# A change to a kernel

A Trainium2 kernel in raw Bass. Each change is traced through the code before it is run; then its result is given, and at the end why.

## The inputs

From the reference program:

~~~python
D_MODEL = 2048
BATCH = 1
SEQ = 256
DEPTH = 1
DEC_BATCH = 8
DEC_SEQ = 1
PAST_LEN = 2048
PAGE_SIZE = 128
GLA_HEADS = 4
GLA_DK = (D_MODEL // 2) // GLA_HEADS
GLA_DV = D_MODEL // GLA_HEADS
GLA_RANK = 16
GLA_TAU = 16
GLA_CHUNK = 64
CONV_DIM = D_MODEL
CONV_WIDTH = 3
PEER_HEADS = 8
N_KEYS = 128
N_EXPERTS = N_KEYS * N_KEYS
PEER_TOPK = 16
DQ_HALF = 128
PEER_BLOCK = 128
EPS = 1e-6
W_IN_WIDTHS = (GLA_HEADS * GLA_DK, GLA_HEADS * GLA_DK, GLA_HEADS * GLA_DV, GLA_HEADS * GLA_DV,
               GLA_RANK, CONV_DIM, CONV_DIM, CONV_DIM, D_MODEL, D_MODEL)
D_IN = sum(W_IN_WIDTHS)
kernel_name = "gla_shortconv_peer_hybrid_step"
_drawn_inputs = setup_inputs
def setup_inputs(seed: int = 0) -> dict:
    key = jax.random.key(seed)
    ks = jax.random.split(key, 20)
    nrm = jax.random.normal
    f32 = jnp.float32
    return {
        "x_prompt": nrm(ks[0], (BATCH, SEQ, D_MODEL), f32),
        "x_sample": nrm(ks[1], (DEC_BATCH, DEC_SEQ, D_MODEL), f32),
        "state_gla": 0.5 * nrm(ks[2], (DEPTH, DEC_BATCH, GLA_HEADS, GLA_DK, GLA_DV), f32),
        "state_conv": nrm(ks[3], (DEPTH, DEC_BATCH, CONV_WIDTH - 1, CONV_DIM), f32),
        "norm1_g": 1.0 + 0.02 * nrm(ks[4], (DEPTH, D_MODEL), f32),
        "w_in": nrm(ks[5], (DEPTH, D_MODEL, D_IN), f32) * D_MODEL ** -0.5,
        "w_alpha_up": nrm(ks[6], (DEPTH, GLA_RANK, GLA_HEADS * GLA_DK), f32) * GLA_RANK ** -0.5,
        "b_alpha": 1.0 + 0.1 * nrm(ks[7], (DEPTH, GLA_HEADS * GLA_DK), f32),
        "gla_norm_g": 1.0 + 0.02 * nrm(ks[8], (DEPTH, GLA_HEADS * GLA_DV), f32),
        "conv_w": nrm(ks[9], (DEPTH, CONV_WIDTH, CONV_DIM), f32) * CONV_WIDTH ** -0.5,
        "conv_b": 0.02 * nrm(ks[10], (DEPTH, CONV_DIM), f32),
        "w_out": nrm(ks[11], (DEPTH, D_MODEL, D_MODEL), f32) * D_MODEL ** -0.5,
        "norm2_g": 1.0 + 0.02 * nrm(ks[12], (DEPTH, D_MODEL), f32),
        "w_query": nrm(ks[13], (DEPTH, D_MODEL, PEER_HEADS * 2 * DQ_HALF), f32) * D_MODEL ** -0.5,
        "sub_keys": nrm(ks[14], (DEPTH, 2, N_KEYS, DQ_HALF), f32) * DQ_HALF ** -0.5,
        "expert_u": nrm(ks[15], (DEPTH, N_EXPERTS, D_MODEL), f32) * D_MODEL ** -0.5,
        "expert_v": 0.1 * nrm(ks[16], (DEPTH, N_EXPERTS, D_MODEL), f32),
        "norm_f_g": 1.0 + 0.02 * nrm(ks[17], (D_MODEL,), f32),
    }
def setup_inputs(seed=0):
    import zlib
    import numpy as np
    out = dict(_drawn_inputs(seed))
    spreads = {}
    factors = {'gla_norm_g': 8.0, 'conv_b': 5.646, 'norm2_g': 8.0, 'norm_f_g': 2.823}
    for name, (base, spread) in spreads.items():
        noise = np.random.default_rng([zlib.crc32(name.encode()), seed]).standard_normal(out[name].shape)
        drawn = base * np.exp(spread * noise) if base else spread * noise
        out[name] = __import__('jax').numpy.asarray(drawn.astype(out[name].dtype))
    for name, factor in factors.items():
        out[name] = (out[name] * factor).astype(out[name].dtype)
    return out
~~~

## The kernel

This version passes the check below. Parts that the changes do not touch are left out, as marked.

~~~python
from contextlib import ExitStack
import concourse.bass as bass
from concourse import mybir
F32 = mybir.dt.float32
F32R = mybir.dt.float32r
U32 = mybir.dt.uint32
ALU = mybir.AluOpType
ACT = mybir.ActivationFunctionType
AX_X = mybir.AxisListType.X
P = 128
EPS = 1e-6
CHUNK = 128
TAU = 16.0
ONE = 1
NEG_BIG = -3.0e38
def hybrid_step(nc, x_prompt, x_sample, state_gla, state_conv, norm1_g, w_in, w_alpha_up, b_alpha,
                gla_norm_g, conv_w, conv_b, w_out, norm2_g, w_query, sub_keys, expert_u, expert_v,
                norm_f_g, y_prompt, y_sample, gla_prompt, conv_prompt, gla_sample, conv_sample):
    D = x_prompt.shape[2]
    TP, TS = x_prompt.shape[1], x_sample.shape[0]
    T = TP + TS
    KT = D // P
    H, DK, DV = state_gla.shape[2:]
    KD = DK // P
    HV = DV // P
    RANK = w_alpha_up.shape[1]
    NKEY = sub_keys.shape[2]
    PH, TOPK = 8, 16
    assert T == 2 * P + TS and KD == 2 and HV == 4 and TS * TOPK == P and NKEY == P
# ... lines 30 to 33 left out
    COL_CB = COL_ALR + RANK
    COL_CC, COL_CX, COL_GA, COL_GB = (COL_CB + D * j for j in (1, 2, 3, 4))
    SIX = (COL_R, COL_GA, COL_CB, COL_CC, COL_CX, COL_GB)
    B_Q, B_K, B_V, B_SIX = 1, 1 + H * KD, 1 + 2 * H * KD, 1 + 2 * H * KD + KT
    SIX_PER_HEAD = 2 * 6 * 2
    B_OUT = B_SIX + H * SIX_PER_HEAD
# ... lines 40 to 47 stand in the diff
        n = min(max(n0 + 1 - B_V, 0), KT)
        for b in range(min(max(n0 + 1 - B_SIX, 0), H * SIX_PER_HEAD)):
            n += (b // 2) % 6 not in (2, 3)
        return n + max(n0 + 1 - B_OUT, 0)
    x_p = x_prompt.rearrange("b (t p) d -> p (b t) d", p=P)
    x_s = x_sample.rearrange("b s d -> (b s) d")
    win = w_in.rearrange("o (k p) n -> p (o k) n", p=P)
# ... lines 55 to 61 left out
    with ExitStack() as ctx:
        top = (nc.sbuf_base + 63) // 64 * 64
        where = [top]
        def sb_at(name, shape, dt, at):
            return nc.alloc_sbuf_tensor_at(name, shape, dt, offset=at)
        def room(nbytes):
            at = where[0]
# ... lines 69 to 71 left out
        def size(shape):
            n = 4
            for s in shape[1:]:
                n *= s
            return n
        def sb(name, shape, dt=F32):
            return sb_at(name, shape, dt, room(size(shape)))
        def sem(name):
            return ctx.enter_context(nc.semaphore(name))
        ident = sb("ident", [P, P])
        causal = sb("causal", [P, P])
        eye8 = sb("eye8", [P, TS, TS])
        gather8 = sb("gather8", [P, TS])
        same_h = sb("same_h", [P, PH])
        own16 = sb("own16", [P, TOPK])
        iota16 = sb("iota16", [P, TOPK])
        pcol = sb("pcol", [P, 120])
        keysT = sb("keysT", [P, 2, NKEY])
        ssq = sb("ssq", [P, 3])
        mean_sq = sb("mean_sq", [P, 3])
# ... lines 92 to 97 stand in the diff
        act_lo = sb("act_lo", [P, KT, T], F32R)
        at_raw = where[0]
        raw = [sb(f"raw{s}", [P, KT, P]) for s in range(4)]
        at_w = where[0]
        w_hi = [sb(f"w_hi{s}", [P, KT, P], F32R) for s in range(2)]
        w_lo = [sb(f"w_lo{s}", [P, KT, P], F32R) for s in range(2)]
        at_qk = room(4 * KT * T)
        qk = sb_at("qk", [P, KT, T], F32, at_qk)
        mT = sb_at("mT", [P, KT, T], F32, at_qk)
        at_la = room(4 * H * KD * T)
        la = sb_at("la", [P, H * KD, T], F32, at_la)
        at_tok = room(4 * 3 * D)
        x_tok = sb_at("x_tok", [P, 3, D], F32, at_tok)
        v_tok = sb_at("v_tok", [P, 3, D], F32, at_tok)
        x2_tok = sb_at("x2_tok", [P, 3, D], F32, at_tok)
        at_head = where[0]
# ... lines 114 to 118 left out
        S = sb("S", [P, KD, DV])
        o_sb = sb("o_sb", [P, DV])
        la_tmp = sb_at("la_tmp", [P, H * KD, T], F32, at_head)
        assert where[0] >= at_head + 2048 + size([P, D]) and where[0] >= at_head + size([P, H * KD, T])
# ... lines 123 to 125 left out
        convT = sb("convT", [P, KT, 2 * TS])
        at_flat = where[0]
        oT = sb("oT", [P, HV, T])
        gss = sb("gss", [P, 8])
        N_S = 8
# ... lines 131 to 141 stand in the diff
        at_gate = where[0]
        gate = sb("gate", [P, HV, T])
        yb = sb("yb", [P, HV, T])
        u_last = sb("u_last", [P, 2 + TS, KT])
# ... lines 146 to 153 stand in the diff
        ACC, MISC, OB, KV0, KV1, OS = 0, 2, 3, 4, 5, 6
        xn_tok = sb_at("xn_tok", [P, 3, D], F32, at_qk)
        x2_junk = sb_at("x2_junk", [P, D], F32, at_act)
        assert at_qk + size([P, 3, D]) + size([P, P]) <= at_tok
        where[0] = at_head + 2112
        h2T = sb("h2T", [P, KT, T])
        at_h2T = at_head + 2112
        spread = sb("spread", [P, P])
        same_j = sb_at("same_j", [P, P], F32, at_qk + size([P, 3, D]))
        q_s = sb("q_s", [P, 2, PH, TS])
        sc = sb("sc", [P, 2, PH, 2, NKEY])
# ... lines 165 to 235 left out
        consts = sem("consts")
        x_in = [sem(f"x_in{t}") for t in range(3)]
        par_in = sem("par_in")
        conv_in = sem("conv_in")
        keys_in = sem("keys_in")
        wau_in = sem("wau_in")
        par_T = sem("par_T")
        par_ready = sem("par_ready")
        raw_in = [sem(f"raw_in{s}") for s in range(4)]
        hi_done = sem("hi_done")
        lo_done = sem("lo_done")
        mm_done = sem("mm_done")
        acc_read = sem("acc_read")
        post_done = sem("post_done")
        ss_done = sem("ss_done")
        ms_done = sem("ms_done")
# ... lines 252 to 258 stand in the diff
        tr_done = sem("tr_done")
        ah_done = sem("ah_done")
        al_done = sem("al_done")
        la_mm = sem("la_mm")
        la_ev = sem("la_ev")
# ... lines 264 to 336 left out
        from_one = (head_done, post_done, decayed, o_mm, o_tr, u_out, os_mm, attn_mm,
# ... lines 338 to 357 left out
        def q_buf(j):
            s = int(Q_SLOTS[j][1])
            return raw[s] if Q_SLOTS[j][0] == "r" else xslot[s]
        def q_landed(j):
            s = int(Q_SLOTS[j][1])
            if Q_SLOTS[j][0] == "r":
                return raw_in[s], 16 * (last_raw(s) // 4 + Q_NTH[j] + 2)
# ... lines 365 to 383 stand in the diff
                for j in range(4):
                    load(4 + j, win[:, :, bass.ds((3 + j) * P + i * (4 * P), P)], i, 4)
            load(B_SIX - 1, win[:, :, (B_SIX - 2) * P:(B_SIX - 1) * P])
            with sp.Fori(0, H) as i:
                for b in range(SIX_PER_HEAD):
                    cg, t, half = b // 12, (b // 2) % 6, b % 2
                    load(B_SIX + b, win[:, :, bass.ds(SIX[t] + (2 * cg + half) * P + i * DV, P)], i, 24)
            for j in range(KT):
                if j == 4:
                    sp.wait_ge(mm_done, B_OUT + 1)
                load(B_OUT + j, wout[:, :, j * P:(j + 1) * P])
            sp.wait_ge(cleared, 1)
            sp.wait_ge(x2_in, 32)
            sp.dma_start(g_row[:], norm2_g.partition_broadcast(P).rearrange("p o d -> p (o d)")).then_inc(row_in, 16)
            sp.wait_ge(al_done, 2 * KT)
            for j in range(2 * PH):
                s = int(Q_SLOTS[j][1])
                if Q_LAST[j] is not None:
                    sp.wait_ge(mm_done, B_QRY + Q_LAST[j] + 1)
                elif Q_SLOTS[j][0] == "r":
                    sp.wait_ge(lo_done, last_raw(s) + 1)
                sp.dma_start(q_buf(j)[:], wqry[:, :, j * P:(j + 1) * P]).then_inc(q_landed(j)[0], 16)
            sp.wait_ge(mm_done, B_END)
            sp.dma_start(gf_row[:], norm_f_g.partition_broadcast(P)).then_inc(row_in, 16)
            for nth, t in enumerate(ORDER):
                sp.wait_ge(y_ready, nth + 1)
                out, src = ((y_prompt.rearrange("b (t p) d -> p (b t) d", p=P)[:, t, :], y_tok[:, t, :]) if t < 2
                            else (y_sample.rearrange("b s d -> (b s) d"), y_tok[0:TS, 2, :]))
                sp.dma_start(out, src).then_inc(y_out, 16)
            sp.wait_ge(conv_copy, 16)
            sp.wait_ge(y_out, 48)
        @block.gpsimd
        def _(pool):
            g = nc.gpsimd
            n = 0
            def made(ins):
                nonlocal n
                n += 1
                ins.then_inc(consts, 1)
            def ones_where(out, pattern, base, mult, first=None):
                made(g.memset(out, 0.0))
                pool.wait_ge(consts, n)
# ... lines 426 to 431 stand in the diff
            made(g.affine_select(out=causal[:], in_=causal[:], compare_op=ALU.is_ge, fill=0.0, base=0,
                                 pattern=[[1, P]], channel_multiplier=-1))
            def sample_rows(m, pat, mult, width):
                made(g.memset(m[:], 1.0))
                pool.wait_ge(consts, n)
                made(g.affine_select(out=m[:], in_=m[:], compare_op=ALU.is_ge, fill=0.0, base=0,
                                     pattern=[[pat, width]], channel_multiplier=mult))
                pool.wait_ge(consts, n)
                made(g.affine_select(out=m[:], in_=m[:], compare_op=ALU.is_ge, fill=0.0, base=TOPK - 1,
                                     pattern=[[-pat, width]], channel_multiplier=-mult))
            sample_rows(gather8, -TOPK, 1, TS)
            made(g.memset(own16[:], 0.0))
            for j in range(TS):
                pool.wait_ge(consts, n)
                made(g.affine_select(out=own16[:], in_=own16[:], compare_op=ALU.not_equal, fill=1.0,
                                     base=-TOPK * j, pattern=[[-1, TOPK]], channel_multiplier=1))
            made(g.memset(same_h[:], 1.0))
            pool.wait_ge(consts, n)
            made(g.affine_select(out=same_h[:], in_=same_h[:], compare_op=ALU.is_ge, fill=0.0, base=0,
                                 pattern=[[-TS, PH]], channel_multiplier=1))
            pool.wait_ge(consts, n)
            made(g.affine_select(out=same_h[:], in_=same_h[:], compare_op=ALU.is_ge, fill=0.0, base=TS - 1,
                                 pattern=[[TS, PH]], channel_multiplier=-1))
# ... lines 455 to 460 stand in the diff
                i, r = n // 2, n % 2
                g.dma_start(v_row[x][:], v_dram[2 * x + r:2 * x + r + 1, i * DV:(i + 1) * DV].partition_broadcast(P)
                            .rearrange("p o v -> p (o v)")).then_inc(v_in[x], 16)
            def load_s(n):
                j, k = s_pair(n % M)
# ... lines 466 to 485 left out
            g.dma_start(x2_tok[:, 0:2, :], x_p).then_inc(x2_in, 16)
            g.dma_start(x2_tok[0:TS, 2, :], x_s).then_inc(x2_in, 16)
# ... lines 488 to 490 left out
            for h in range(PH):
                pool.wait_ge(consts, n)
                made(g.affine_select(out=same_j[:].rearrange("p (j r) -> p j r", j=TS),
                                     in_=same_j[:].rearrange("p (j r) -> p j r", j=TS),
                                     compare_op=ALU.not_equal, fill=1.0, base=-TS * h,
                                     pattern=[[-1, TS], [0, TOPK]], channel_multiplier=1))
# ... lines 497 to 526 left out
        def _(act):
            a = nc.scalar
            def hi(n0, i=0, L=0):
                if n0 == B_OUT:
                    act.sem_inc(hi_done, 1)
                    return
                s = raw_slot(n0)[0]
                act.wait_ge(raw_in[s], raw_loads(n0, i, L))
# ... lines 535 to 578 stand in the diff
                    a.activation(la_tmp[:], la[:], ACT.Abs).then_inc(la_step, 1)
                if step == 1:
                    act.wait_ge(la_step, 1)
                    a.activation(la_tmp[:], la_tmp[:], ACT.Exp, scale=-1.0).then_inc(la_step, 1)
                if step == 2:
                    act.wait_ge(la_step, 2)
                    a.activation(la_tmp[:], la_tmp[:], ACT.Ln, bias=1.0).then_inc(la_step, 1)
            def qkv_block(n0, i, L, out):
                act.wait_ge(mm_done, n0 + 1 + i * L)
                if n0 + 2 < B_QRY:
                    hi(n0 + 2, i, L)
                evac_wait(n0, i, L)
                a.activation(out, bank[ACC + n0 % 2][:, 0:T], ACT.Copy).then_inc(acc_read, 1)
# ... lines 592 to 597 stand in the diff
            with act.Fori(0, 4) as i:
                for b in range(4):
                    qkv_block(B_V + b, i, 4, stage[(B_V + b) % 2][:])
            act.wait_ge(la_ready, 1)
            act.wait_ge(la_step, 5)
            a.activation(cols[:, :, 6:8], cols[:, :, 4:6], ACT.Exp).then_inc(la_ready, 1)
            a.activation(decS[:], la[:, :, TP:T], ACT.Exp, scale=1.0 / TAU).then_inc(la_ready, 1)
            def chunk_exps(i, c):
# ... lines 606 to 612 left out
                a.activation(dq0[:], bt, ACT.Exp, scale=1.0 / TAU).then_inc(exps, 1)
# ... lines 614 to 621 left out
            def out_scale(i, c):
# ... lines 623 to 626 left out
                a.activation(o_sb[:], src[:], ACT.Copy, scale=gss[:, 4:5]).then_inc(o_ready, 1)
            def out_turned(i, c):
# ... lines 629 to 631 left out
                if c < 2:
                    a.activation(oT[:, :, c * P:(c + 1) * P], bank[KV1][:].rearrange("p (b t) -> p b t", b=HV),
                                 ACT.Copy).then_inc(oT_ready, 1)
                else:
                    a.activation(oT[:, :, TP:T].rearrange("p b (g r) -> p b g r", r=2),
                                 bank[OB][:].rearrange("p (b g x) -> p b g x", b=HV, x=32)[:, :, :, 0:2],
                                 ACT.Copy).then_inc(oT_ready, 1)
            for i in range(H):
                for b in range(SIX_PER_HEAD):
                    n0 = B_SIX + i * SIX_PER_HEAD + b
                    cg, t, half = b // 12, (b // 2) % 6, b % 2
                    src = bank[ACC + n0 % 2][:, 0:T]
                    act.wait_ge(mm_done, n0 + 1)
# ... lines 645 to 649 left out
                    if t == 0:
                        act.wait_ge(post_done, ONE + posts(n0 - 2))
                        a.activation(tR[half][:], src, ACT.Copy)
                        a.activation(tA[half][:], src, ACT.Sigmoid).then_inc(acc_read, 1)
                    elif t == 1:
                        a.activation(gate[:, q, :], src, ACT.Sigmoid).then_inc(acc_read, 1)
# ... lines 656 to 670 left out
                    if b in S_BLOCK:
# ... lines 672 to 676 left out
                        a.activation(kv_at(m)[:], v_row[m % 4][:], ACT.Copy,
                                     scale=qk[:, H * KD + i * KD + k, TP + j:TP + j + 1]).then_inc(kv_ready, 1)
# ... lines 679 to 694 left out
            def h2_part(k):
                act.wait_ge(h2_turned, k + 1)
                a.activation(h2T[:, k, :], bank[4 + k % 4][:, 0:T], ACT.Copy,
                             scale=pcol[:, 80 + KT + k:81 + KT + k]).then_inc(h2T_ready, 1)
# ... lines 699 to 725 left out
            def query_out(n0):
                half, h = (n0 - B_QRY) % 2, (n0 - B_QRY) // 2
# ... lines 728 to 731 left out
            def scores_out(n0):
                half, h = (n0 - B_QRY) % 2, (n0 - B_QRY) // 2
# ... lines 734 to 745 left out
            def y_norm(t):
# ... lines 747 to 753 left out
                a.activation(root[0:q, t:t + 1], mean_sq[0:q, t:t + 1], ACT.Sqrt).then_inc(y_root, 1)
            n_diag = 0
            query_head(0)
            act.wait_ge(rs_done, 2)
# ... lines 758 to 763 left out
            for b in range(1, N_BLK + 1):
# ... lines 765 to 771 left out
                for s in range(TOPK):
# ... lines 773 to 777 left out
                    a.activation(diag[n_diag % N_DIAG][:], ident[:], ACT.Copy,
                                 scale=w_all[:, col:col + 1]).then_inc(diag_ready, 1)
                    n_diag += 1
                if b == S_U + 1:
                    act.wait_ge(ws_ready, 1)
                    for s in range(PH):
                        a.activation(diag_s[s][:], gather8[:], ACT.Copy, scale=w_s[:, s:s + 1]).then_inc(diag_s_ready, 1)
# ... lines 785 to 789 left out
                if b == 6:
                    for j in range(4):
                        act.wait_ge(rep_mm, j + 1)
                        a.activation(xs_rep[:, j * 512:(j + 1) * 512], bank[j][:], ACT.Copy).then_inc(rep_ready, 1)
# ... lines 794 to 803 left out
        def _(dve):
            v = nc.vector
            count = [0]
            def lo(n0, i=0, L=0):
                if n0 == B_OUT:
                    dve.sem_inc(lo_done, 1)
                    return
                s = raw_slot(n0)[0]
                dve.wait_ge(hi_done, n0 + 1 + i * L)
# ... lines 813 to 848 stand in the diff
            v.memset(q_sel[:], 0.0).then_inc(chain, 1)
# ... lines 850 to 858 stand in the diff
                v.tensor_scalar(la[:, m, :], bank[2 + m % 6][:, 0:T],
                                pcol[:, 80 + 2 * KT + m:81 + 2 * KT + m], None, ALU.add).then_inc(la_ev, 1)
            for b in range(3):
                lo(B_Q + b + 2)
            dve.wait_ge(la_step, 3)
            v.scalar_tensor_tensor(out=la[:], in0=la[:], scalar=0.0, in1=la_tmp[:], op0=ALU.min,
                                   op1=ALU.subtract).then_inc(la_step, 1)
# ... lines 866 to 868 left out
            for m in range(H * KD):
                if m == H * KD // 2:
                    lo(B_Q + 5)
                for c in range(2):
                    run = la[:, m, c * P:(c + 1) * P]
                    v.tensor_tensor_scan(run, attn[:], run, 0.0, ALU.mult, ALU.add).then_inc(chain, 1)
# ... lines 875 to 881 left out
            dve.sem_inc(la_ready, 1)
# ... lines 883 to 895 left out
            def head_step(i, b, link):
                n0 = B_SIX + i * SIX_PER_HEAD + b
                cg, t, half = b // 12, (b // 2) % 6, b % 2
# ... lines 899 to 901 left out
                dve.wait_ge(acc_read, ONE + n0 + 1)
                dve.wait_ge(post_done, ONE + posts(n0 - 1))
                up = u_pad[half]
                if t == 0:
                    v.tensor_tensor(tR[half][:], tR[half][:], tA[half][:], ALU.mult).then_inc(post_done, 1)
                elif t == 1:
                    v.scalar_tensor_tensor(out=gate[:, q, :], in0=gate[:, q, :], scalar=par(q),
                                           in1=tR[half][:], op0=ALU.mult, op1=ALU.mult).then_inc(post_done, 1)
                elif t == 4:
# ... lines 911 to 915 left out
                    dve.sem_inc(u_ready, 1)
# ... lines 917 to 974 left out
            for i in range(H):
                links = [0]
                base = N0 + 1 + 2 * H * KD
# ... lines 978 to 1052 left out
            def pick(r, rows):
                shape = [rows, TOPK, TOPK]
# ... lines 1055 to 1117 left out
            def y_add(t):
# ... lines 1119 to 1122 left out
                for j in range(4):
                    part = y_tok[0:q, t, j * 512:(j + 1) * 512]
# ... lines 1125 to 1139 left out
            R = PH * TS
# ... lines 1141 to 1168 left out
            v.tensor_copy(pick_j[0:TS], ident[0:TS, 0:TS].unsqueeze(1).broadcast_to([TS, PH, TS])).then_inc(pick_ready, 1)
            dve.wait_ge(row_in, 16)
            dve.wait_ge(mm_done, B_QRY + 1)
# ... lines 1172 to 1176 left out
            for b in range(N_BLK + 1):
                for s in range(TOPK):
# ... lines 1179 to 1204 left out
                    if b == ROWS and s in (9, 12):
                        if s == 9:
                            dve.wait_ge(mm_done, B_END)
# ... lines 1208 to 1222 left out
            y_scale(1)
        @block.tensor
        def _(pe):
            mm = nc.tensor.matmul
            tr = nc.tensor.transpose
# ... lines 1228 to 1250 stand in the diff
                    mm(bank[7][:, 0:P], ident[:], ident[:], start=True, stop=True)
            def project(n0, i=0, L=0, parts_from=None):
                pe.wait_ge(lo_done, n0 + 1 + i * L)
                if n0:
                    pe.wait_ge(acc_read, ONE + n0 - 1 + i * L)
                out = bank[ACC + n0 % 2][:, 0:T]
                for k in range(KT):
                    hi_, lo_ = w_hi[n0 % 2][:, k, :], w_lo[n0 % 2][:, k, :]
                    if parts_from is not None and k % 2 == 0:
                        pe.wait_ge(al_done, parts_from + k + 2)
                    mm(out, hi_, act_hi[:, k, :], start=(k == 0), stop=False)
                    mm(out, hi_, act_lo[:, k, :], start=False, stop=False)
                    ins = mm(out, lo_, act_hi[:, k, :], start=False, stop=(k == KT - 1))
                ins.then_inc(mm_done, 1)
            def to_tokens(n0, i=0, L=0):
                pe.wait_ge(acc_read, ONE + n0 + 1 + i * L)
                pe.wait_ge(post_done, ONE + posts(n0 - 2) + i * L)
                b = bank[MISC + n0 % 2]
                st = stage[n0 % 2]
                for t in range(2):
                    tr(b[:, t * P:(t + 1) * P], st[:, t * P:(t + 1) * P], ident[:])
# ... lines 1272 to 1308 stand in the diff
                for b in range(4):
                    project(B_Q + 4 + b, i, 4)
            pe.wait_ge(la_ev, H * KD)
            project(B_V)
            for i in range(3):
                for b in range(4):
                    project(B_V + b + 1, i, 4)
                    to_tokens(B_V + b, i, 4)
            for b in range(KT - 4, KT):
                if b + 1 < KT:
                    project(B_V + b + 1)
# ... lines 1320 to 1379 left out
            def turn_u():
                pe.wait_ge(u_read, H * HV)
                tr(bank[7][0:2 * KT, 0:P], u_last[:, 0:2, :].rearrange("p r q -> p (r q)"), ident[:])
                tr(bank[7][:, P:2 * P], u_last[:, 2:2 + TS, :].rearrange("p j q -> p (j q)"), ident[:]).then_inc(u_tr, 1)
# ... lines 1384 to 1401 left out
            def query(n0, ks):
                j = n0 - B_QRY
                if 0 in ks:
                    landed_, count = q_landed(j)
                    pe.wait_ge(landed_, count)
                    pe.wait_ge(acc_read, ONE + n0 - 1)
# ... lines 1408 to 1412 left out
                if KT - 1 in ks:
                    ins.then_inc(mm_done, 1)
            def scores(n0):
                j = n0 - B_QRY
                pe.wait_ge(acc_read, ONE + n0 + 1)
# ... lines 1418 to 1425 left out
            def weigh(b, s, nth, first, final):
# ... lines 1427 to 1429 left out
                for j in range(4):
                    ins = mm(bank[sum_bank(t) + j][:], diag[nth % N_DIAG][:], ring[k][:, j * 512:(j + 1) * 512],
                             start=first, stop=final)
                ins.then_inc(pe_used, 1)
            def weigh_s(s):
                k = ring_slot(VS_, 0, s)
                if s == 0:
                    pe.wait_ge(diag_s_ready, PH)
                    pe.wait_ge(y_sum, 4)
                pe.wait_ge(ring_in[k], landed(VS_, 0, s))
                for j in range(4):
                    ins = mm(bank[sum_bank(2) + j][0:TS, :], diag_s[s][:], ring[k][:, j * 512:(j + 1) * 512],
# ... lines 1442 to 1447 stand in the diff
            query(B_QRY, range(6, 12))
            turn_h2(KT - 1)
            query(B_QRY, range(12, KT))
            query(B_QRY + 1, every_k)
            scores(B_QRY)
            scores(B_QRY + 1)
            for h in range(1, 5):
                for half in range(2):
                    query(B_QRY + 2 * h + half, every_k)
                for half in range(2):
                    scores(B_QRY + 2 * h + half)
            R = PH * TS
            nth = 0
            for b in range(1, N_BLK + 1):
                for s in range(TOPK):
                    if on_pe(b - 1, s):
# ... lines 1464 to 1469 left out
                        if final:
                            pe.wait_ge(pe_used, eaten(V_, b - 1, s))
                            pe.sem_inc(sum_ready, 1)
                    if b == S_V and s % 2:
                        weigh_s(s // 2)
                        if s // 2 == PH - 1:
                            pe.wait_ge(pe_used, eaten(VS_, 0, PH - 1))
                            pe.sem_inc(sum_ready, 1)
                    for m, h in enumerate(QUERIES.get(b, ())):
                        if s % 2 == 0 and 8 * m <= s < 8 * m + 8:
                            half, part = s % 8 // 4, s % 4 // 2
# ... lines 1481 to 1484 left out
                    if b == 6 and s == 4:
                        pe.wait_ge(h2_ready, 3)
                        pe.wait_ge(consts, N_CONSTS + N_LATE_CONSTS)
                        pe.wait_ge(acc_read, ONE + B_END)
# ... lines 1489 to 1507 left out
_INS = ["x_prompt", "x_sample", "state_gla", "state_conv", "norm1_g", "w_in", "w_alpha_up", "b_alpha",
        "gla_norm_g", "conv_w", "conv_b", "w_out", "norm2_g", "w_query", "sub_keys", "expert_u", "expert_v",
        "norm_f_g"]
def kernel(**inputs):
# ... lines 1512 to 1520 left out
    xp, xs, sg, sc = (inputs[n].shape for n in _INS[:4])
    outs = [xp, xs, (sg[0], xp[0], *sg[2:]), (sc[0], xp[0], *sc[2:]), sg, sc]
    for n, shape in enumerate(outs):
# ... lines 1524 to 1527 left out
~~~

## The check

Each version is built for the chip and then run in the instruction-level simulator with its race detector on. The run must end, and the outputs must be finite and agree with the reference within bounds. A version can fail by a data race, a semaphore race, a deadlock, NaN or inf, wrong values, a read of memory that it has not written, or a refusal by the build. The simulator fills memory that was never written with NaN and refuses most reads of bytes that still belong to an earlier tile.

## Change 1, to the kernel above

~~~diff
--- before.py
+++ after.py
@@ -40,8 +40,9 @@
     B_QRY = B_OUT + KT
     B_END = B_QRY + 2 * PH
     N_PAR = 6
-    WARM = (12, 14)
-    N_CONSTS, N_LATE_CONSTS = 22, 12
+    WARM = (16, 16, 4)
+    STRIP = 32
+    N_CONSTS, N_LATE_CONSTS = 25, 12
     N_LINKS = 17
     POSTS = 2 * 4 * 2
     def posts(n0):
@@ -92,6 +93,8 @@
         root = sb("root", [P, 3])
         rstd = sb("rstd", [P, 3])
         xs_part = sb("xs_part", [P, 2])
+        ssq_b = sb("ssq_b", [P, 1])
+        mean_b = sb("mean_b", [P, 1])
         keep = where[0]
         at_act = where[0]
         act_hi = sb("act_hi", [P, KT, T], F32R)
@@ -131,11 +134,12 @@
         at_ring = room(N_S * 4 * DV)
         s_ring = [sb_at(f"s_ring{s}", [P, DV], F32, at_ring + 4 * s * DV) for s in range(N_S)]
         sq_junk = [sb_at(f"sq_junk{t}", [P, D], F32, at_ring + t * size([P, D])) for t in range(2)]
-        xs_flat = sb_at("xs_flat", [P, P], F32, at_flat)
-        xs_junk = sb_at("xs_junk", [P, P], F32, at_flat + size([P, P]))
+        xs_flat, xs_junk, xs_n, same_s, xs_g = (sb_at(name, [P, P], F32, at_flat + n * size([P, P])) for n, name in
+                                                enumerate(("xs_flat", "xs_junk", "xs_n", "same_s", "xs_g")))
         q_sel = sb("q_sel", [P, KD, TS, 32])
         v_row = [sb_at(f"v_row{s}", [P, DV], F32, at_tok + 2 * size([P, D]) + s * size([P, DV])) for s in range(4)]
         kv_even = sb("kv_even", [P, DV])
+        at_tA = where[0]
         tA = [sb(f"tA{s}", [P, T]) for s in range(2)]
         tR = [sb(f"tR{s}", [P, T]) for s in range(2)]
         u_pad = [sb(f"u_pad{s}", [P, 2 + T]) for s in range(2)]
@@ -146,8 +150,8 @@
         u_rows = sb("u_rows", [P, 2, P])
         wau = sb_at("wau", [P, H * DK], F32, at_gate)
         prow = sb_at("prow", [P, P], F32, at_head)
-        krow = sb_at("krow", [P, 2, P], F32, at_head + 512)
-        crow = sb_at("crow", [P, D], F32, at_head + 2048)
+        krow = sb_at("krow", [P, 2, P], F32, at_tA)
+        crow = sb_at("crow", [P, 2, P], F32, at_tA + size([P, T]))
         alr = sb_at("alr", [P, T], F32, at_gate + size([P, HV, T]))
         stage = [sb_at(f"stage{s}", [P, T], F32, at_head + 1056 * s) for s in range(2)]
         bank = [ctx.enter_context(nc.psum_tensor(f"bank{b}", [P, 512], F32)) for b in range(8)]
@@ -252,7 +256,16 @@
         xs_in = sem("xs_in")
         xs_ss = sem("xs_ss")
         xs_mm = sem("xs_mm")
+        xs_scaled = sem("xs_scaled")
+        xs_tr = sem("xs_tr")
+        xs_up = sem("xs_up")
+        xs_hi = sem("xs_hi")
+        xs_lo = sem("xs_lo")
         x1_ss = sem("x1_ss")
+        xp_done = sem("xp_done")
+        hi_half = sem("hi_half")
+        lo_half = sem("lo_half")
+        wau_clear = sem("wau_clear")
         rt_done = sem("rt_done")
         rs_done = sem("rs_done")
         xn_done = sem("xn_done")
@@ -365,19 +378,27 @@
             return xslot_in[s], 16 * (Q_NTH[j] + 1)
         @block.sync
         def _(sp):
-            for counter in from_one:
-                sp.sem_inc(counter, ONE)
-            for t in range(2):
-                sp.dma_start(x_tok[:, t, :], x_p[:, t, :]).then_inc(x_in[t], 16)
-            sp.dma_start(x_tok[0:TS, 2, :], x_s).then_inc(x_in[2], 16)
+            sp.dma_start(x_tok[:, 0, :], x_p[:, 0, :]).then_inc(x_in[0], 16)
+            for half in range(2):
+                part = slice(half * (D // 2), (half + 1) * (D // 2))
+                sp.dma_start(x_tok[:, 1, part], x_p[:, 1, part]).then_inc(x_in[1 + half], 16)
             def load(n0, src, i=0, L=0):
                 s = raw_slot(n0)[0]
                 if n0 >= 4:
                     sp.wait_ge(lo_done, n0 - 3 + i * L)
                 sp.dma_start(raw[s][:], src).then_inc(raw_in[s], 16)
             load(0, win[:, :, COL_ALR:COL_ALR + P])
-            for n in (1, 2, 3):
+            for counter in from_one:
+                sp.sem_inc(counter, ONE)
+            load(1, win[:, :, 0:P])
+            sp.wait_ge(wau_clear, 1)
+            for x in range(4):
+                sp.dma_start(wau[STRIP * x:STRIP * x + RANK, :], w_alpha_up.rearrange("o r n -> (o r) n")).then_inc(wau_in, 16)
+            for n in (2, 3):
                 load(n, win[:, :, (n - 1) * P:n * P])
+            sp.dma_start(krow[:], sub_keys.rearrange("o s n d -> n (o s) d")).then_inc(keys_in, 16)
+            sp.dma_start(crow[:], state_conv.rearrange("o j s (q c) -> (o j s q) c", c=P)
+                         .rearrange("(h p) c -> p h c", p=P)).then_inc(conv_in, 16)
             sp.dma_start(conv_sample.rearrange("o j s d -> (o j) s d")[:, 0, :],
                          state_conv.rearrange("o j s d -> (o j) s d")[:, 1, :]).then_inc(conv_copy, 16)
             with sp.Fori(0, 7) as i:
@@ -426,6 +447,12 @@
                 made(g.affine_select(out=out, in_=out, compare_op=ALU.not_equal, fill=1.0, base=base,
                                      pattern=pattern, channel_multiplier=mult))
             ones_where(ident[:], [[-1, P]], 0, 1)
+            same = same_s[:].rearrange("p (s c) -> p s c", s=TS)
+            made(g.memset(same_s[:], 1.0))
+            for sign, base in ((-1, 0), (1, KT - 1)):
+                pool.wait_ge(consts, n)
+                made(g.affine_select(out=same, in_=same, compare_op=ALU.is_ge, fill=0.0, base=base,
+                                     pattern=[[sign * KT, TS], [0, KT]], channel_multiplier=-sign))
             ones_where(eye8[:], [[1, TS], [-1, TS]], 0, 0)
             made(g.memset(causal[:], 1.0))
             pool.wait_ge(consts, n)
@@ -455,6 +482,12 @@
             made(g.iota(iota16[:], pattern=[[1, TOPK]], base=0, channel_multiplier=0,
                         allow_small_or_imprecise_dtypes=True))
             assert n == N_CONSTS, n
+            pool.wait_ge(rs_done, 1)
+            for part in (2, 3):
+                cols_ = slice(part * 512, (part + 1) * 512)
+                for t in range(2):
+                    g.tensor_scalar(x_tok[:, t, cols_], x_tok[:, t, cols_], rstd[:, t:t + 1], None,
+                                    ALU.mult).then_inc(xp_done, 1)
             pool.wait_ge(post_done, ONE + KT)
             g.dma_start(v_dram[:], v_tok[0:TS, 2, :]).then_inc(v_out, 16)
             def load_v(n, x):
@@ -535,44 +568,36 @@
                 a.activation(w_hi[n0 % 2][:], raw[s][:], ACT.Copy).then_inc(hi_done, 1)
             def evac_wait(n0, i, L):
                 act.wait_ge(post_done, ONE + posts(n0 - 4) + i * (POSTS if L == 24 else L if n0 >= B_V else 0))
-            def load_small():
-                act.dma_start(xs_flat[:], x_sample.rearrange("b s (c p) -> (b s c) p", p=P)).then_inc(xs_in, 16)
-                at = 0
-                for rows in (norm1_g, norm2_g, b_alpha, gla_norm_g, conv_w.rearrange("o j c -> (o j) c"), conv_b):
-                    rows = rows.rearrange("j (r c) -> (j r) c", c=P)
-                    r = {0: 80, 1: 80 + KT, 2: 80 + 2 * KT, 3: 0, 4: KT, 5: 4 * KT}[at]
-                    act.dma_start(prow[r:r + rows.shape[0], :], rows).then_inc(par_in, 16)
-                    at += 1
-                act.dma_start(krow[:], sub_keys.rearrange("o s n d -> n (o s) d")).then_inc(keys_in, 16)
-                act.dma_start(crow[0:2 * TS, :], state_conv.rearrange("o j s d -> (o j s) d")).then_inc(conv_in, 16)
-                act.dma_start(wau[0:RANK, :], w_alpha_up.rearrange("o r n -> (o r) n")).then_inc(wau_in, 16)
-            def act_parts(p, gcol):
-                for k in range(KT):
-                    act.wait_ge(tr_done, KT * p + k + 1)
-                    a.activation(act_hi[:, k, :], bank[2 + k % 6][:, 0:T], ACT.Copy,
-                                 scale=pcol[:, gcol + k:gcol + k + 1]).then_inc(ah_done, 1)
-            load_small()
+            act.dma_start(xs_flat[:], x_sample.rearrange("b s (c p) -> (b s c) p", p=P)).then_inc(xs_in, 16)
+            for r, rows in ((80, norm1_g), (80 + KT, norm2_g), (80 + 2 * KT, b_alpha), (0, gla_norm_g),
+                            (KT, conv_w.rearrange("o j c -> (o j) c")), (4 * KT, conv_b)):
+                rows = rows.rearrange("j (r c) -> (j r) c", c=P)
+                act.dma_start(prow[r:r + rows.shape[0], :], rows).then_inc(par_in, 16)
             act.wait_ge(chain, 3)
             a.activation(root[:], mean_sq[:], ACT.Sqrt).then_inc(rt_done, 1)
             act.wait_ge(xs_in, 16)
             a.activation(xs_junk[:], xs_flat[:], ACT.Square, accum_out=xs_part[:, 0:1]).then_inc(xs_ss, 1)
             act.wait_ge(x_in[0], 16)
             a.activation(sq_junk[0][:], x_tok[:, 0, :], ACT.Square, accum_out=ssq[:, 0:1]).then_inc(ss_done, 1)
-            act.wait_ge(par_T, 1)
-            a.activation(pcol[:], bank[2][:, 0:120], ACT.Copy).then_inc(par_ready, 1)
-            act.wait_ge(par_T, 2)
-            a.activation(keysT[:], bank[3][:, 0:2 * NKEY].rearrange("p (s n) -> p s n", s=2), ACT.Copy).then_inc(par_ready, 1)
             act.wait_ge(ms_done, 1)
             a.activation(root[:], mean_sq[:], ACT.Sqrt).then_inc(rt_done, 1)
-            act.wait_ge(par_T, 3)
-            a.activation(convT[:], bank[4][:, 0:KT * 2 * TS].rearrange("p (k r) -> p k r", k=KT), ACT.Copy).then_inc(par_ready, 1)
-            hi(0)
+            act.wait_ge(par_T, 1)
+            a.activation(pcol[:], bank[1][:, 0:120], ACT.Copy).then_inc(par_ready, 1)
             act.wait_ge(par_ready, 1)
-            act_parts(0, 80)
-            hi(1)
+            for k in range(KT):
+                act.wait_ge(tr_done, k + 1)
+                a.activation(act_hi[:, k, 0:TP], bank[2 + k % 6][:, 0:TP], ACT.Copy,
+                             scale=pcol[:, 80 + k:81 + k]).then_inc(ah_done, 1)
+                if k == 5:
+                    act.wait_ge(xs_up, 1)
+                    a.activation(act_hi[:, :, TP:T], xs_g[:].rearrange("p (c s) -> p c s", s=TS), ACT.Copy).then_inc(xs_hi, 1)
+            act.sem_inc(hi_done, 1)
+            act.wait_ge(raw_in[1], 16)
+            a.activation(w_hi[1][:, 0:KT // 2, :], raw[1][:, 0:KT // 2, :], ACT.Copy).then_inc(hi_half, 1)
+            a.activation(w_hi[1][:, KT // 2:KT, :], raw[1][:, KT // 2:KT, :], ACT.Copy).then_inc(hi_done, 1)
             act.wait_ge(mm_done, 1)
             hi(2)
-            a.activation(alr[0:RANK, :], bank[ACC][0:RANK, 0:T], ACT.Copy).then_inc(acc_read, 1)
+            a.activation(alr[:], bank[ACC][:, 0:T], ACT.Copy).then_inc(acc_read, 1)
             def log_decay(step):
                 if step == 0:
                     act.wait_ge(la_ev, H * KD)
@@ -592,6 +617,9 @@
             for b in range(4):
                 qkv_block(B_Q + b, 0, 0, qk[:, b, :])
                 log_decay(b)
+            act.wait_ge(par_T, 3)
+            a.activation(keysT[:], bank[4][:, 2 * P:4 * P].rearrange("p (s n) -> p s n", s=2), ACT.Copy).then_inc(par_ready, 1)
+            a.activation(convT[:], bank[4][:, 0:2 * P].rearrange("p (r q) -> p q r", q=KT), ACT.Copy).then_inc(par_ready, 1)
             with act.Fori(0, 3) as i:
                 for b in range(4):
                     qkv_block(B_Q + 4 + b, i, 4, qk[:, bass.ds(i * 4 + 4 + b, 1), :].rearrange("p o t -> p (o t)"))
@@ -813,36 +841,64 @@
                 v.tensor_tensor(w_lo[n0 % 2][:], raw[s][:], w_hi[n0 % 2][:].bitcast(F32),
                                 ALU.subtract).then_inc(lo_done, 1)
             def norm():
+                half = D // 2
                 dve.wait_ge(x_in[1], 16)
-                v.tensor_tensor_reduce(sq_junk[1][:], x_tok[:, 1, :], x_tok[:, 1, :], 1.0, 0.0, ALU.mult, ALU.add,
-                                       ssq[:, 1:2]).then_inc(x1_ss, 1)
+                v.tensor_tensor_reduce(sq_junk[1][:, 0:half], x_tok[:, 1, 0:half], x_tok[:, 1, 0:half], 1.0, 0.0, ALU.mult,
+                                       ALU.add, ssq[:, 1:2]).then_inc(x1_ss, 1)
                 dve.wait_ge(x1_ss, 1)
+                v.tensor_scalar(mean_b[:], ssq[:, 1:2], 1.0 / D, EPS, ALU.mult, ALU.add)
+                dve.wait_ge(xs_mm, 1)
+                dve.wait_ge(rt_done, 1)
+                v.tensor_scalar(mean_sq[:, 2:3], bank[6][:, 0:1], 1.0 / D, EPS, ALU.mult, ALU.add)
+                dve.wait_ge(x_in[2], 16)
+                v.tensor_tensor_reduce(sq_junk[1][:, half:D], x_tok[:, 1, half:D], x_tok[:, 1, half:D], 1.0, 0.0, ALU.mult,
+                                       ALU.add, ssq_b[:]).then_inc(x1_ss, 1)
                 dve.wait_ge(ss_done, 1)
                 dve.sem_inc(ss_done, 2)
-                dve.wait_ge(rt_done, 1)
-                v.tensor_scalar(mean_sq[:, 0:2], ssq[:, 0:2], 1.0 / D, EPS, ALU.mult, ALU.add)
-                dve.wait_ge(xs_mm, 1)
-                v.tensor_scalar(mean_sq[0:TS, 2:3], bank[6][0:TS, 0:1], 1.0 / D, EPS, ALU.mult, ALU.add).then_inc(ms_done, 1)
+                v.tensor_scalar(mean_sq[:, 0:1], ssq[:, 0:1], 1.0 / D, EPS, ALU.mult, ALU.add)
+                dve.wait_ge(x1_ss, 2)
+                v.scalar_tensor_tensor(out=mean_sq[:, 1:2], in0=ssq_b[:], scalar=1.0 / D, in1=mean_b[:],
+                                       op0=ALU.mult, op1=ALU.add).then_inc(ms_done, 1)
                 dve.wait_ge(rt_done, 2)
                 v.reciprocal(rstd[:], root[:]).then_inc(rs_done, 1)
                 dve.wait_ge(rs_done, 1)
-                dve.wait_ge(x_in[2], 16)
-                v.tensor_scalar(x_tok[0:TS, 2, :], x_tok[0:TS, 2, :], rstd[0:TS, 2:3], None, ALU.mult).then_inc(xn_done, 1)
-                for half in range(2):
-                    part = slice(half * (D // 2), (half + 1) * (D // 2))
+                for part in range(2):
+                    cols_ = slice(part * 512, (part + 1) * 512)
                     for t in range(2):
-                        v.tensor_scalar(x_tok[:, t, part], x_tok[:, t, part], rstd[:, t:t + 1], None,
+                        v.tensor_scalar(x_tok[:, t, cols_], x_tok[:, t, cols_], rstd[:, t:t + 1], None,
                                         ALU.mult).then_inc(xn_done, 1)
-            def act_parts(p, gcol):
+                    if part == 0:
+                        v.tensor_scalar(xs_n[:], xs_flat[:], rstd[:, 2:3], None, ALU.mult).then_inc(xs_scaled, 1)
+            def act_parts():
+                xs = xs_g[:].rearrange("p (c s) -> p c s", s=TS)
+                dve.wait_ge(par_ready, 1)
                 for k in range(KT):
-                    dve.wait_ge(ah_done, (2 * p) * KT + k + 1)
-                    v.scalar_tensor_tensor(out=act_lo[:, k, :], in0=bank[2 + k % 6][:, 0:T],
-                                           scalar=pcol[:, gcol + k:gcol + k + 1],
-                                           in1=act_hi[:, k, :].bitcast(F32),
+                    dve.wait_ge(ah_done, k + 1)
+                    v.scalar_tensor_tensor(out=act_lo[:, k, 0:TP], in0=bank[2 + k % 6][:, 0:TP],
+                                           scalar=pcol[:, 80 + k:81 + k],
+                                           in1=act_hi[:, k, 0:TP].bitcast(F32),
                                            op0=ALU.mult, op1=ALU.subtract).then_inc(al_done, 1)
+                    if k == 3:
+                        dve.wait_ge(xs_tr, 1)
+                        v.tensor_tensor(xs, bank[1][:, 2 * P:3 * P].rearrange("p (s c) -> p c s", c=KT),
+                                        pcol[:, 80:80 + KT].unsqueeze(2).broadcast_to([P, KT, TS]),
+                                        ALU.mult).then_inc(xs_up, 1)
+                    if k == 7:
+                        dve.wait_ge(xs_hi, 1)
+                        v.tensor_tensor(act_lo[:, :, TP:T], xs, act_hi[:, :, TP:T].bitcast(F32),
+                                        ALU.subtract).then_inc(xs_lo, 1)
+                dve.wait_ge(mm_done, 1)
+                dve.sem_inc(lo_done, 1)
+                dve.wait_ge(hi_half, 1)
+                v.tensor_tensor(w_lo[1][:, 0:KT // 2, :], raw[1][:, 0:KT // 2, :], w_hi[1][:, 0:KT // 2, :].bitcast(F32),
+                                ALU.subtract).then_inc(lo_half, 1)
+                dve.wait_ge(hi_done, 2)
+                v.tensor_tensor(w_lo[1][:, KT // 2:KT, :], raw[1][:, KT // 2:KT, :], w_hi[1][:, KT // 2:KT, :].bitcast(F32),
+                                ALU.subtract).then_inc(lo_done, 1)
             v.memset(ssq[:], 1.0).then_inc(chain, 1)
             v.memset(mean_sq[:], 1.0).then_inc(chain, 1)
             v.memset(xs_part[:], 0.0).then_inc(chain, 1)
+            v.memset(wau[:], 0.0).then_inc(wau_clear, 1)
             for s in range(2):
                 v.memset(u_pad[s][:], 0.0).then_inc(chain, 1)
             v.memset(gss[:], 1.0).then_inc(chain, 1)
@@ -850,9 +906,7 @@
             N0 = 7
             dve.wait_ge(chain, N0)
             norm()
-            act_parts(0, 80)
-            lo(0)
-            lo(1)
+            act_parts()
             lo(2)
             for m in range(H * KD):
                 dve.wait_ge(la_mm, m + 1)
@@ -1228,23 +1282,39 @@
             def turn(k):
                 if k >= 6:
                     pe.wait_ge(al_done, k - 5)
-                if k % (KT // 2) == 0:
-                    pe.wait_ge(xn_done, 3 if k == 0 else 5)
+                if k == 0:
+                    pe.wait_ge(xn_done, 2)
+                if k == 4:
+                    pe.wait_ge(xn_done, 4)
+                if k in (8, 12):
+                    pe.wait_ge(xp_done, 2 if k == 8 else 4)
                 b = bank[2 + k % 6]
-                for t in range(3):
-                    q = P if t < 2 else TS
-                    ins = tr(b[:, t * P:t * P + q], x_tok[0:q, t, k * P:(k + 1) * P], ident[0:q, 0:q])
+                for t in range(2):
+                    ins = tr(b[:, t * P:(t + 1) * P], x_tok[:, t, k * P:(k + 1) * P], ident[:])
                 ins.then_inc(tr_done, 1)
-            def first_high(k):
-                if k == 0:
-                    pe.wait_ge(hi_done, 1)
-                pe.wait_ge(al_done, k + 1)
-                mm(bank[ACC][:, 0:T], w_hi[0][:, k, :], act_hi[:, k, :], start=(k == 0), stop=False)
-                mm(bank[ACC][:, 0:T], w_hi[0][:, k, :], act_lo[:, k, :], start=False, stop=False)
-            def first_low():
-                pe.wait_ge(lo_done, 1)
-                for k in range(KT):
-                    ins = mm(bank[ACC][:, 0:T], w_lo[0][:, k, :], act_hi[:, k, :], start=False, stop=(k == KT - 1))
+            def rank_rows(g):
+                pe.wait_ge(al_done, 4 * g + 4)
+                if g == 0:
+                    pe.wait_ge(xs_lo, 1)
+                    pe.wait_ge(raw_in[0], 16)
+                for part, act_ in enumerate((act_hi, act_lo)):
+                    for x in range(4):
+                        k = 4 * g + x
+                        ins = mm(bank[ACC][STRIP * x:STRIP * x + STRIP, 0:T], raw[0][:, k, 0:STRIP], act_[:, k, :].bitcast(F32),
+                                 start=(g == 0 and part == 0), stop=(g == KT // 4 - 1 and part == 1))
+                if g == KT // 4 - 1:
+                    ins.then_inc(mm_done, 1)
+            def first_queries():
+                for half in range(2):
+                    if half == 0:
+                        pe.wait_ge(lo_half, 1)
+                    else:
+                        pe.wait_ge(lo_done, 2)
+                    for k in range(half * KT // 2, (half + 1) * KT // 2):
+                        out = bank[ACC + 1][:, 0:T]
+                        mm(out, w_hi[1][:, k, :], act_hi[:, k, :], start=(k == 0), stop=False)
+                        mm(out, w_hi[1][:, k, :], act_lo[:, k, :], start=False, stop=False)
+                        ins = mm(out, w_lo[1][:, k, :], act_hi[:, k, :], start=False, stop=(k == KT - 1))
                 ins.then_inc(mm_done, 1)
             def warm(n):
                 for _ in range(n):
@@ -1272,37 +1342,42 @@
                 mm(b[0:TS, 2 * P:3 * P], st[:, TP:T], ident[:], start=True, stop=True).then_inc(v_tr, 1)
             pe.wait_ge(consts, 2)
             warm(WARM[0])
+            pe.wait_ge(consts, 5)
+            pe.wait_ge(xs_ss, 1)
+            mm(bank[6][:, 0:2], same_s[:], xs_part[:], start=True, stop=True).then_inc(xs_mm, 1)
+            warm(WARM[1])
             pe.wait_ge(par_in, 16 * N_PAR)
-            tr(bank[2][:, 0:120], prow[0:120, :], ident[0:120, 0:120]).then_inc(par_T, 1)
-            pe.wait_ge(keys_in, 16)
-            for s in range(2):
-                ins = tr(bank[3][:, s * P:(s + 1) * P], krow[:, s, :], ident[:])
-            ins.then_inc(par_T, 1)
-            pe.wait_ge(conv_in, 16)
-            R = 2 * TS
-            for k in range(KT):
-                ins = tr(bank[4][:, k * R:(k + 1) * R], crow[0:R, k * P:(k + 1) * P], ident[0:R, 0:R])
-            ins.then_inc(par_T, 1)
-            pe.wait_ge(consts, N_CONSTS)
-            pe.wait_ge(xs_ss, 1)
-            mm(bank[6][0:TS, 0:2], gather8[:], xs_part[:], start=True, stop=True).then_inc(xs_mm, 1)
-            warm(WARM[1])
-            pe.wait_ge(par_ready, 3)
+            tr(bank[1][:, 0:120], prow[0:120, :], ident[0:120, 0:120]).then_inc(par_T, 1)
+            warm(WARM[2])
             for k in range(KT):
                 turn(k)
-                if k >= 3:
-                    first_high(k - 3)
-            for k in range(KT - 3, KT):
-                first_high(k)
-            first_low()
-            project(B_Q)
-            pe.wait_ge(wau_in, 16)
+                if k == 2:
+                    pe.wait_ge(xs_scaled, 1)
+                    tr(bank[1][:, 2 * P:3 * P], xs_n[:], ident[:]).then_inc(xs_tr, 1)
+                if k == 11:
+                    rank_rows(0)
+                if k == 14:
+                    rank_rows(1)
+            rank_rows(2)
+            rank_rows(3)
+            pe.wait_ge(par_ready, 1)
+            first_queries()
+            pe.wait_ge(wau_in, 64)
+            pe.wait_ge(consts, N_CONSTS)
             pe.wait_ge(acc_read, ONE + 1)
             for m in range(H * KD):
                 if m >= 6:
                     pe.wait_ge(la_ev, m - 5)
-                mm(bank[2 + m % 6][:, 0:T], wau[0:RANK, m * P:(m + 1) * P], alr[0:RANK, :],
+                mm(bank[2 + m % 6][:, 0:T], wau[:, m * P:(m + 1) * P], alr[:],
                    start=True, stop=True).then_inc(la_mm, 1)
+            pe.wait_ge(la_ev, H * KD)
+            pe.wait_ge(conv_in, 16)
+            pe.wait_ge(keys_in, 16)
+            for h in range(2):
+                tr(bank[4][:, h * P:(h + 1) * P], crow[:, h, :], ident[:])
+            for h in range(2):
+                ins = tr(bank[4][:, (2 + h) * P:(3 + h) * P], krow[:, h, :], ident[:])
+            ins.then_inc(par_T, 2)
             for b in range(1, 4):
                 project(B_Q + b)
             for i in range(3):
@@ -1442,6 +1517,7 @@
                              start=(s == 0), stop=(s == PH - 1))
                 ins.then_inc(pe_used, 1)
             every_k = range(KT)
+            pe.wait_ge(par_ready, 3)
             query(B_QRY, range(0, 6))
             to_tokens(B_QRY - 1)
             turn_h2(KT - 2)
~~~

### Trace

1. The diff in order.
- `WARM`, `STRIP`, `N_CONSTS` 22→25.
- New `ssq_b`, `mean_b`; `xs_n`, `same_s`, `xs_g` at `at_flat`; `krow`/`crow` move to `at_tA`.
- New semaphores.
- sync: `x_tok[:,1]` loads in halves, the third x tile goes, `from_one` moves behind `load(0)`, four `wau` strips.
- gpsimd: `same_s`, and scaling of `x_tok` columns 1024 to 2047.
- ACT: small loads, `pcol` from bank 1, prompt/sample split of `act_hi`, block 0 without conversion, halves of `w_hi[1]`, late `keysT`/`convT` from bank 4.
- DVE: new `norm`, `act_parts`, `wau` memset.
- PE: `same_s` matmul in bank 6, transposes into banks 1 and 4, `rank_rows`, `first_queries`, full-height decay matmul, later `par_ready` waits.

2. Constants. `ident` makes counts 1 and 2; `same_s` adds a memset and two selects, counts 3 to 5. `pe.wait_ge(consts, 5)` is exact, and 22+3=25. The selects keep p-16s>=0 and 15-p+16s>=0, so row 16s+c belongs to sample s.

3. Overlays. Five tiles of 512 B use 2560 B at `at_flat`, inside `oT` of 4·264·4=4224 B. `krow` takes 1024 B in `tA[0]` (1056 B); `crow` takes 1024 B from +1056. The assert puts the end of `la_tmp` at or before the later `at_flat`, so `la_tmp` misses them. `tA` is written only in the head blocks, after PE's transposes and later `mm_done` counts. These close.

4. Is the ONE seed still ahead of each counter? `load(0)` now precedes it, so `raw_in[0]` and `mm_done` 1 alone would not order it. ACT's first `acc_read` increment is the `alr` copy, behind `act.wait_ge(raw_in[1], 16)`; `load(1)` follows the seeds. PE's `acc_read >= 2` therefore needs the seed and that copy.

5. Norm. `mean_b` has no increment of its own, yet its reader waits for `x1_ss` 2, raised by a later instruction of the strict FIFO DVE. `mean_sq` column 2 waits for `rt_done` 1, so ACT's dummy sqrt has read it. `x_in[1]` and `x_in[2]` each reach 16 for one half. `xs_flat` reaches DVE through `xs_in`, `xs_ss`, `xs_mm`. `scalar_tensor_tensor` gives ssq_b/D + (ssq/D + EPS), the right mean.

6. Scaling. DVE's part 0 is k 0..3 (`xn_done` 2), part 1 k 4..7 (4). gpsimd's parts 2 and 3 are k 8..11 and 12..15; turns 8 and 12 wait for `xp_done` 2 and 4. gpsimd waits for `rs_done` 1, which follows all loads through the sums, and touches SBUF only.

7. The k loop, for a cycle. PE after turn 2 waits `xs_scaled`, which DVE raises after part 0 without needing PE again. DVE at k=3 waits `xs_tr`; ACT at k=5 waits `xs_up`; DVE at k=7 waits `xs_hi`; PE at k=11 waits `al_done` 4 and `xs_lo`. Turn 11 needs only `al_done` 6. At k=14, `rank_rows(1)` needs 8 while turn 14 already needed 9. The last two wait for 12 and 16. No cycle.

8. `rank_rows`. Strip x writes bank 0 partitions 32x..32x+31 for k=4g+x. `start` is true for g=0, part 0, once per strip. The Trainium skill's PSUM page says the clear covers bank × quadrants written, so the four groups do not clear each other. Weight columns 16..31 are loaded finite values; `wau` rows there are zero from `wau_clear`. PE waits `wau_in` 64, all four DMAs. The 128-row contraction with `alr` adds the four strips.

9. Block 0 and 1 counts. `lo_done` 1 comes after `mm_done` 1, so block 4's load does not overwrite `raw[0]` under PE. First half of block 1 uses `lo_half`, second `lo_done` 2; `hi_done` 2 needs the sequencer increment plus the second half. `lo(2)` then needs 3. Bank 1 for `first_queries` is behind `par_ready` 1 and, through `xs_lo`, the DVE read.

10. Late parameters. PE waits `la_ev` 8 before bank 4; `krow` and `crow` waits are present; `par_T` goes 1→3 by one increment of 2 on an engine instruction. The overview states compute semaphores by 1; whether the builder takes 2 is not shown, so no fault is taken. `crow` row 16r+q matches `"p (r q) -> p q r"`. Later bank 4 writers come behind ACT's subsequent `acc_read`.

11. Bank 1 earlier. PE writes `tr(bank[1][:, 0:120], ...)` with `par_T`; ACT reads it with `a.activation(pcol[:], bank[1][:, 0:120], ACT.Copy)`. Then PE writes `tr(bank[1][:, 2 * P:3 * P], xs_n[:], ident[:])`. Does anything place this second write behind ACT's read? Its waits are `xn_done` 2 and `xs_scaled` 1. Both come from DVE after `rs_done`, which rests on `rt_done` 2, ACT's sqrt. In ACT's queue that sqrt stands before the `pcol` copy, so it says nothing about the copy being finished. DVE's own `dve.wait_ge(par_ready, 1)` stands in `act_parts`, after `xs_scaled`. PE's first `par_ready` wait is after `rank_rows(3)`; turns 0 to 2 have no `al_done` wait. The old `pe.wait_ge(par_ready, 3)` before the turns is removed. No path is found.

12. Do disjoint columns save it? Columns 0..119 and 256..383 are 480 B and 512 B of one 2 KiB bank, on the same quadrants. The PSUM page says a TensorE write against a ScalarE read of one bank × quadrant collides also at disjoint columns, and must be guarded by bank. In time, the copy is short, while `xs_scaled` trails the sqrt by a reciprocal and three vector operations, and four warm matmuls plus six transposes follow `par_T`; actual overlap is unlikely. Ordering by semaphore is nevertheless absent.

13. Other bank reuse: bank 6 holds the sum read by DVE before `ms_done`, and turn 4 waits `xn_done` 4. Banks 2 to 7 are recycled with `al_done`. These close.

14. Weighing. The counts, the arithmetic and the overlays hold. The one open fault is ACT's read of bank 1 beside PE's sample transpose, with nothing between them. A detector that judges by ordering per bank reports it; one that judges by bytes or by simulated times would let the version pass. The forecast is a PSUM bank conflict, with real doubt.

Verdict before the run: it fails with a data race (chance of passing: 46 in 100).

### Result

The version failed with a data race.

~~~text
PsumBankConflict: PSUM bank conflict (core 0): Activation READ(bank1) and the earlier PE WRITE(bank1) both use PSUM bank 1, partitions 0-31, and nothing orders them: the earlier instruction is PE instruction #45 and engine Activation is only synchronized with PE instructions through #34.
Prior Instruction I-8225 :  PE Matmult wait:S[xs_scaled]>=1 out=[dt.float32@bank1_set+256:[[512, 128], [1, 128]]] in=[dt.float32@ident_49_set:[[128, 128], [1, 128]], dt.float32@xs_n_107_set:[[128, 128], [1, 128]]] start_tensor_calc=True stop_tensor_calc=True is_transpose=True tile_size=(128, 128) tile_position=(0, 0)  update:S[xs_tr]++1
Current Instruction I-3151 : ACT Activation wait:S[par_T]>=1 out=[dt.float32@pcol_56_set:[[120, 128], [1, 120]]] in=[dt.float32@bank1_set:[[512, 128], [1, 120]], 0, 1, 0] func=ActivationFunctionType.Copy  update:S[par_ready]++1
~~~

## Trying a fix

Steps 11 and 12 found this: PE instruction #45, the `xs_tr` transpose into bank 1, against ACT's `pcol` read; ACT is synchronized with PE only through #34, presumably the `par_T` transpose. The transpose needs `par_ready` 1 first; waiting there leaves turns 0 to 2 ungated.

~~~diff
--- before.py
+++ after.py
@@ -1354,4 +1354,5 @@
                 if k == 2:
                     pe.wait_ge(xs_scaled, 1)
+                    pe.wait_ge(par_ready, 1)
                     tr(bank[1][:, 2 * P:3 * P], xs_n[:], ident[:]).then_inc(xs_tr, 1)
                 if k == 11:
~~~

`par_ready` 1 is raised when the `pcol` copy completes, so the second write of bank 1 comes after the read. That copy needs only `par_T` 1 and earlier ACT work, none of which needs `xs_tr`, so no cycle arises. The later increments to 3 come after the one counted. DVE's read of bank 1 precedes `first_queries` through `xs_lo`. The main risk is a second fault hidden behind this early stop, perhaps in left-out lines. Chance of passing: 84 in 100.

The patched version passed the check.

The run confirms that the wait orders the `xs_n` transpose behind the `pcol` copy and that no further fault stops the check; the patched version was not run on a chip. It cures the fault. It makes the sample transpose, and the PE work queued behind it, wait for that copy, and leaves the later `pe.wait_ge(par_ready, 1)` redundant. Another place is DVE's queue, before the instruction that raises `xs_scaled`.

## Why change 1 failed

The deciding rule is the Trainium skill's PSUM page: a TensorE write and a ScalarE read of one bank × quadrant collide even at disjoint columns, raising `PSUM_COLLISION` with mostly wrong reads. A chip would be harmed whenever the two overlap in time; how often is not run. Before the change the parameters lay in bank 2, and `pe.wait_ge(par_ready, 3)` stood before the turns.

The trace in hindsight. The forecast was right. Step 11 decided it, and step 12 supplied the disjoint-column rule and the right count of instructions between.

The result settles the doubt of steps 12 and 14: the checker reports the two accesses although their columns are disjoint, and the ground it gives is that nothing orders them. No simulated times are printed. The message names the PE transpose as the earlier instruction and ACT's copy as the current one, so it does not bear out step 12's estimate that the copy would be over first. The `par_T` increment of 2, left open in step 10, stands unchanged in the patched version, which passed. Step 10's line on later bank 4 writers rests partly on left-out lines.

To carry over. When a change lets PE write a PSUM bank that ScalarE or VectorE may still be reading on the same quadrants, check that the write is ordered after that read's completion, directly or through another engine. A wait that rests only on an earlier instruction in the reader's queue is not enough, and disjoint columns give no protection.
